# A change to a kernel

A Trainium2 kernel in raw Bass. Each change is traced through the code before it is run; then its result is given, and at the end why.

## The inputs

From the reference program:

~~~python
D_MODEL = 1024
BATCH = 1
SEQ = 256
DEPTH = 2
GRID_W = 64
CTX_LEN = 256
D_MIX = D_MODEL
HEAD_DIM = 64
ATT_W = D_MIX // 2
N_HEADS = ATT_W // HEAD_DIM
N_KV_HEADS = 2
GQA_GROUP = N_HEADS // N_KV_HEADS
KV_W = N_KV_HEADS * HEAD_DIM
CONV_W = D_MIX // 4
FOUR_W = D_MIX - ATT_W - CONV_W
FOUR_HEADS = 4
FOUR_HEAD_DIM = FOUR_W // FOUR_HEADS
CONV_K = 31
WINDOW = 128
BLOCK = 128
ROPE_BASE = 10000.0
EPS = 1e-6
NEG_INF = -1e30
SPLITS = (ATT_W, KV_W, KV_W, ATT_W, CONV_W, CONV_W, CONV_W, FOUR_W, FOUR_W)
IN_W = ATT_W + 2 * KV_W + ATT_W + 3 * CONV_W + 2 * FOUR_W
DEPTH_2 = 1
ROPE_THETA = 10000.0
RMS_EPS = 1e-6
Q_BLOCK = 128
A_HEADS = 8
A_KV_HEADS = 2
IDX_HEADS = 4
IDX_DIM = 64
TOPK_MAX = 256
B_PATTERNS = ((128, 1), (512, 4), (2048, 16))
B_N_GROUPS = 3
B_HEADS = 8
MEM_LEN = 256
M_HEADS = 4
M_HEAD_DIM = 128
BRANCH_WIDTH = 512
N_BRANCHES = 3
MOE_GROUPS = 4
EXPERTS_PER_GROUP = 4
N_EXPERTS = 16
MOE_TOPK = 2
EXPERT_HIDDEN = 512
IN_WIDTH = 6212
def setup_inputs(seed=0):
    out = dict(first_inputs(seed))
    for name, value in second_inputs(seed + 1).items():
        if name != "x":
            out[name + "_2"] = value
    return out
def setup_inputs(seed=0):
    import zlib
    import numpy as np
    out = dict(_drawn_inputs(seed))
    spreads = {}
    factors = {'attn_sink': 8.0,
     'conv_b': 3.333,
     'conv_ln_g': 4.75,
     'conv_ln_b': 3.989,
     'b_four': 4.503,
     'g_mem_2': 8.0,
     'b_gate_2': 2.725,
     'b_group_2': 29.84,
     'b_sub_2': 43.792,
     'g_final_2': 7.774,
     'g_ffn_2': 6.942}
    for name, (base, spread) in spreads.items():
        noise = np.random.default_rng([zlib.crc32(name.encode()), seed]).standard_normal(out[name].shape)
        drawn = base * np.exp(spread * noise) if base else spread * noise
        out[name] = jnp.asarray(drawn.astype(out[name].dtype))
    for name, factor in factors.items():
        out[name] = (out[name] * factor).astype(out[name].dtype)
    return out
~~~

## The kernel

This version passes the check below. Parts that the changes do not touch are left out, as marked.

~~~python
from contextlib import ExitStack
import numpy as np
import concourse.bass as bass
from concourse import mybir
ALU = mybir.AluOpType
ACT = mybir.ActivationFunctionType
AX = mybir.AxisListType
F32 = mybir.dt.float32
P = 128
D = 1024
KT = D // P
SEQ = 256
TT = SEQ // P
DEPTH = 2
# ... lines 15 to 17 left out
N_EXP, EPG, TOPK = 16, 4, 64
# ... lines 19 to 22 left out
IN1 = 20
# ... lines 24 to 26 left out
AT = {AQ + i: i for i in range(5)} | {IQ + i: 5 + i for i in range(3)} | {BQ + i: 8 + i for i in range(24)} \
    | {MQ + i: 32 + i for i in range(4)} | {MK + i: 36 + i for i in range(4)}
ADA = 24
N_HEAD_BLOCKS = DEPTH * (ADA + IN1 + KT) + IN2 + 8 + ADA + 12 + KT
# ... lines 31 to 38 stand in the diff
                  ("g_mix", 8), ("g_mem", 8), ("g_ffn", 8), ("g_final", 8), ("b_gate", 24),
                  ("conv_w0", 62), ("conv_w1", 62), ("conv_b0", 2), ("conv_b1", 2), ("ln_g0", 2), ("ln_g1", 2),
                  ("ln_b0", 2), ("ln_b1", 2), ("b_four0", 2), ("b_four1", 2), ("sink", 16), ("b_route", 20),
                  ("eps", 1)]:
    COL[_name] = (_n, _n + _w)
    _n += _w
# ... lines 45 to 51 stand in the diff
C1 = {}
_n = 0
for _name, _w in [("rot", 128), ("cos", 256), ("sin", 256), ("dft0", 512), ("dft1", 512), ("bc", 128), ("bs", 128),
                  ("band0", 512), ("band1", 512)]:
# ... lines 56 to 60 left out
for _name, _w in [("rot", 128), ("cos", 256), ("sin", 256), ("dil0", 384), ("dil1", 768), ("zero", 256),
                  ("causal0", 128), ("causal1", 256)]:
# ... lines 63 to 65 left out
def constants():
    f = np.float32
    c0, c1, c2 = np.zeros((P, N_C0), f), np.zeros((P, N_C1), f), np.zeros((P, N_C2), f)
    i = np.arange(P)
    c0[:, slice(*C0["ident"])] = np.eye(P)
# ... lines 71 to 76 stand in the diff
        freq = f(10000.0) ** (-np.arange(half, dtype=f) / f(half))
        ang = (pos_of[i // (2 * half) % 2][:, tok].astype(f) * freq[d % half][:, None]).astype(f)
        c[:, slice(*table["cos"])] = np.cos(ang)
        c[:, slice(*table["sin"])] = np.sin(ang)
# ... lines 81 to 94 left out
    same = (i[:, None] // HD) == (i[None, :] // HD)
# ... lines 96 to 108 left out
def build(nc, w_stream, x_in, mem_in, cols_in, wfour_in, wsmall_in, c0_in, c1_in, c2_in, out):
    ctx = ExitStack()
    with ctx:
        def sb(name, shape):
            return ctx.enter_context(nc.sbuf_tensor(name, shape, F32))
        def sem(name):
            return ctx.enter_context(nc.semaphore(name))
        ring = sb("ring", [P, SLOTS, UNIT, KT * P])
        X = sb("X", [P, 2, KT, SEQ])
        H = sb("H", [P, 2, KT, SEQ])
# ... lines 119 to 122 left out
        RI = sb("RI", [P, 512])
        MOD = sb("MOD", [P, DEPTH, ADA, 2])
        GS = sb("GS", [P, KT, 2])
        SC = sb("SC", [P, KT, 2])
# ... lines 127 to 130 left out
        S = sb("S", [P, 2, 772])
        PT = sb("PT", [P, 2, 768])
        SQ = sb("SQ", [P, 2, 512])
        RT = sb("RT", [P, 2, SEQ])
        c0 = sb("c0", [P, N_C0])
# ... lines 136 to 141 stand in the diff
        CM = sb("CM", [P, TT, N_EXP])
        P1 = PR.rearrange("p (t s) n -> p t s n", s=2)
        YB = Y.rearrange("p (t s) n -> p t s n", s=2)
        U = UN[:, 0:1144].rearrange("p (t s n) -> p t s n", t=2, s=2)
        CV = UN[:, 1144:2168].rearrange("p (t s n) -> p t s n", t=2, s=2)
# ... lines 147 to 152 left out
        AVT = UN[:, 3072:3328].rearrange("p (t n) -> p t n", t=TT)
        MVT = UN[:, 3328:4352].rearrange("p (t n) -> p t n", t=TT)
        X1 = X[:, 1, :, :].rearrange("p k n -> p (k n)")
        DS = X1[:, 0:512].rearrange("p (t n) -> p t n", t=TT)
# ... lines 157 to 166 stand in the diff
        unit_in = [sem(f"unit_in{i}") for i in range(SLOTS)]
        unit_free = sem("unit_free")
        cols_in_s, x_in_s, consts_in, mem_in_s, c2_in_s, out_s = (
            sem(n) for n in ("cols_in", "x_in", "consts_in", "mem_in", "c2_in", "out_stored"))
        lin_ready, lin_taken = sem("lin_ready"), sem("lin_taken")
        aux_ready, aux_taken = sem("aux_ready"), sem("aux_taken")
        scores_ready, scores_taken = sem("scores_ready"), sem("scores_taken")
        bias_ready, probs_ready, sink_in = (sem(n) for n in ("bias_ready", "probs_ready", "sink_in"))
        silu_c, sinks_ready, pads_ready = sem("silu_c"), sem("sinks_ready"), sem("pads_ready")
        sq_ready, sq_used = sem("sq_ready"), sem("sq_used")
        dve_step = sem("dve_step")
        roped, conv_done, conv_sq, conv_norm, conv_act = (
            sem(n) for n in ("roped", "conv_done", "conv_sq", "conv_norm", "conv_act"))
        idx_mask, merged, gains_ready = sem("idx_mask"), sem("merged"), sem("gains_ready")
# ... lines 181 to 190 stand in the diff
        def t0(name):
            return c0[:, slice(*C0[name])]
        def t1(name):
            return cb[:, slice(*C1[name])]
# ... lines 195 to 239 left out
        turn = {}
        T_LAST = {}
        V_TURN = {}
        block = ctx.enter_context(nc.Block())
# ... lines 244 to 250 stand in the diff
                    pe.wait_ge(lin_taken, n - 1)
                at["lin"] += 1
                if key is not None:
                    turn[key] = n
                return lin[n % 2]
            def aux_bank(key=None):
                n = at["aux"]
                if n >= 2:
                    pe.wait_ge(aux_taken, n - 1)
                at["aux"] += 1
# ... lines 261 to 281 stand in the diff
                for k in range(KT):
                    pe.wait_ge(sq_ready, at["sq"] * KT + k + 1)
                    m = mm(bank[:, 0:ns * SEQ], t0("ones_d"), SQ[:, k % 2, 0:ns * SEQ], start=k == 0, stop=k == KT - 1)
# ... lines 285 to 293 stand in the diff
                mm(aux_bank(("rot", key))[:, 0:SEQ], cb[:, 0:P], src, start=True, stop=True).then_inc(aux_ready, 1)
            def turn_tile(key, n_done, v, n):
                pe.wait_ge(lin_taken, n_done + 1)
                bank = aux_bank(("turn", key))
                for j in range(n):
                    m = tr(bank[:, j * P:(j + 1) * P], SQ[:, v % 2, j * P:(j + 1) * P], t0("ident"))
                m.then_inc(aux_ready, 1)
            def attention(name):
                items = STAGES[name]
                for i in range(len(items) + 2):
# ... lines 304 to 324 left out
                    if i >= 2:
                        it, g = items[i - 2], first[name] + i - 2
                        pe.wait_ge(lin_taken, T_LAST[g] + 1)
# ... lines 328 to 332 left out
                        m.then_inc(aux_ready, 1)
            def outputs_turned(name, key, base, ns):
                pe.wait_ge(aux_taken, V_TURN[first[name] + len(STAGES[name]) - 1] + 1)
                for j in range(4):
                    bank = aux_bank((key, j))
# ... lines 338 to 350 stand in the diff
                    n = 512 if both else 256
                    bank = lin_bank((L, t))
                    product(bank[:, 0:n], (lambda k: H[:, 0:2, k, :]) if both else (lambda k: H[:, 0, k, :]),
                            (lambda k: pe.wait_ge(shifted[L], 2 * k + 2)) if t == 0 else None).then_inc(lin_ready, 1)
# ... lines 355 to 448 left out
            pe.wait_ge(aux_taken, turn["turn", ("in2", MV + 3)] + 1)
# ... lines 450 to 456 left out
            for mp in range(4):
                for t in (2 * mp, 2 * mp + 1):
                    for b in range(3):
                        bank = lin_bank(("gate", t, b))
                        product(bank[:, 0:SEQ], lambda k: H[:, 0, k, :]).then_inc(lin_ready, 1)
# ... lines 462 to 474 stand in the diff
                product(bank[:, 0:SEQ], lambda k: H[:, 1, k, :],
                        (lambda k: pe.wait_ge(merged, k + 1)) if t == 0 else None).then_inc(aux_ready, 1)
            mean_square("ffn", 1)
            bank = aux_bank("route")
            for tt in range(TT):
                for k in range(KT):
                    pe.wait_ge(normed["ffn"], k + 1)
# ... lines 482 to 527 stand in the diff
            for k in range(KT):
                pe.wait_ge(sq_ready, at["sq"] * KT + k + 1)
                m = mm(bank[:, 0:SEQ], t0("ones_d"), SQ[:, k % 2, 0:SEQ], start=k == 0, stop=k == KT - 1)
                m.then_inc(lin_ready if k == KT - 1 else sq_used, 1)
        @block.sync
        def _(sp):
            def load(u, slot):
                src = w_stream[u] if isinstance(u, int) else w_stream[bass.ds(u, 1)].rearrange("u p b n -> (u p) b n")
                sp.dma_start(ring[:, slot, :, :], src).then_inc(unit_in[slot], 16)
# ... lines 537 to 539 left out
            with sp.Fori(1, rounds) as r:
                for slot in range(SLOTS):
                    sp.wait_ge(unit_free, SLOTS * r + slot - SLOTS + 1)
                    load(SLOTS * r + slot, slot)
# ... lines 544 to 549 stand in the diff
        @block.scalar
        def _(act):
            fn = nc.scalar.activation
            at = {"lin": 0, "sq": 0}
            def take():
                n = at["lin"]
                at["lin"] += 1
                act.wait_ge(lin_ready, n + 1)
                return lin[n % 2]
            def squares(name, src, ns, ready):
                for k in range(KT):
                    ready(k)
                    if k >= 2:
                        act.wait_ge(sq_used, (KT - 1) * at["sq"] + k - 1)
# ... lines 564 to 568 left out
            def attention(name):
                items = STAGES[name]
                sinks = sum(x["sink"] is not None for n_, its in STAGES.items() for x in its if first[n_] < first[name])
                for i in range(len(items) + 1):
# ... lines 573 to 583 left out
                    if i >= 1:
                        it, g = items[i - 1], first[name] + i - 1
                        if g >= 2:
                            act.wait_ge(aux_ready, V_TURN[g - 2] + 1)
                        for a in range(0, it["w"], 512):
                            b = min(a + 512, it["w"])
                            fn(PT[:, g % 2, a:b], take()[:, 0:b - a], ACT.Copy).then_inc(lin_taken, 1)
            act.dma_start(cols[:, :], cols_in).then_inc(cols_in_s, 16)
            act.dma_start(X[:, :, :, :], x_in).then_inc(x_in_s, 16)
            act.dma_start(c0[:, :], c0_in).then_inc(consts_in, 16)
            act.dma_start(cb[:, :], c1_in).then_inc(consts_in, 16)
            act.dma_start(wfour[:, :, :, :], wfour_in).then_inc(consts_in, 16)
# ... lines 596 to 602 stand in the diff
                last = (lambda k: None) if layer == 0 else (lambda k: act.wait_ge(aux_taken, turn["l0", "out", k] + 1))
# ... lines 604 to 609 stand in the diff
                        fn(H[:, s, k, :], H[:, s, k, :], ACT.Identity, bias=MOD[:, layer, k, s:s + 1]).then_inc(shifted[L], 1)
                v = 0
                for t in range(IN1):
                    n = 2 if layer == 0 or t in (KK, VV) else 1
                    bank = take()[:, 0:n * SEQ]
                    if t == VV or FU <= t < GA:
                        if v >= 2:
                            act.wait_ge(aux_ready, turn["turn", (L, FU + v - 3 if v > 2 else VV)] + 1)
                        fn(SQ[:, v % 2, 0:n * SEQ], bank, ACT.Copy).then_inc(lin_taken, 1)
                        v += 1
                    else:
                        f = ACT.Sigmoid if t < CA else ACT.Silu if t >= GA else ACT.Copy
                        fn(P1[:, t, 0:n, :], bank, f).then_inc(lin_taken, 1)
                n = ns * SEQ
                fn(RS[:, 0:n], take()[:, 0:n], ACT.Sqrt, bias=col("eps")).then_inc(lin_taken, 1)
                act.wait_ge(conv_norm, layer + 1)
                for t in range(2):
# ... lines 627 to 633 stand in the diff
            act.dma_start(X[:, 1, :, :], mem_in).then_inc(mem_in_s, 16)
            squares("mix", lambda k: X[:, 0, k, :], 1, lambda k: act.wait_ge(normed["fin1"], k + 1))
            squares("mem", lambda k: X[:, 1, k, :], 1, lambda k: act.wait_ge(mem_in_s, 16))
            v = 0
            turned = [AV] + list(range(BV, MQ)) + list(range(MV, MV + 4))
            for t in range(MV + 4):
                bank = take()[:, 0:SEQ]
                if t in turned:
                    if v >= 2:
                        act.wait_ge(aux_ready, turn["turn", ("in2", turned[v - 2])] + 1)
                    fn(SQ[:, v % 2, 0:SEQ], bank, ACT.Copy).then_inc(lin_taken, 1)
                    v += 1
                else:
                    fn(PR[:, AT[t], :], bank, ACT.Copy).then_inc(lin_taken, 1)
            for name in "abm":
                attention(name)
            for t in range(KT):
# ... lines 651 to 668 stand in the diff
                fn(SQ[:, k % 2, 0:SEQ], X[:, 0, k, :], ACT.Square).then_inc(sq_ready, 1)
            act.wait_ge(lin_ready, at["lin"] + 1)
            fn(RS[:, 0:SEQ], lin[0][:, 0:SEQ], ACT.Sqrt, bias=col("eps")).then_inc(lin_taken, 1)
        @block.gpsimd
        def _(pool):
# ... lines 674 to 684 left out
        def _(dve):
            v = nc.vector
            at = {"aux": 0, "step": 0}
            def step(ins):
                at["step"] += 1
                ins.then_inc(dve_step, 1)
                return at["step"]
            def after(n):
                dve.wait_ge(dve_step, n)
            def take(key=None):
                n = at["aux"]
                assert key is None or turn[key] == n, (key, turn[key], n)
                at["aux"] += 1
                dve.wait_ge(aux_ready, n + 1)
                return aux[n % 2]
            def norm(name, src, dst, gain, ns):
                n = ns * SEQ
                dve.wait_ge(lin_taken, turn[name] + 1)
                after(step(v.reciprocal(RI[:, 0:n], RS[:, 0:n])))
                for k in range(KT):
                    for s in range(ns):
                        v.scalar_tensor_tensor(out=dst(k, s), in0=src(k, s), scalar=gain(k, s), in1=RI[:, s * SEQ:(s + 1) * SEQ],
# ... lines 707 to 713 stand in the diff
            def gains(layer, n):
                after(n)
                for s in range(2):
                    n = step(v.scalar_tensor_tensor(out=GS[:, :, s], in0=MOD[:, layer, KT:2 * KT, s], scalar=1.0,
# ... lines 718 to 720 left out
            def rope(key, x, cos, sin):
# ... lines 722 to 724 left out
                v.tensor_tensor(RT[:, b, :], bank[:, 0:SEQ], sin, ALU.mult).then_inc(aux_taken, 1)
# ... lines 726 to 752 left out
            for layer in range(DEPTH):
                L = f"l{layer}"
# ... lines 755 to 762 left out
                last = {}
# ... lines 764 to 766 left out
                def conv(n_taps):
                    for _ in range(min(n_taps, len(taps))):
# ... lines 769 to 771 left out
                        if k == 0:
                            ins = v.tensor_scalar(CV[:, t, 0:ns, :], u, w, col(f"conv_b{layer}", t), ALU.mult, ALU.add)
                        else:
                            ins = v.scalar_tensor_tensor(out=CV[:, t, 0:ns, :], in0=u, scalar=w, in1=CV[:, t, 0:ns, :],
# ... lines 776 to 794 left out
                for t in range(2):
                    ins = v.tensor_tensor(CV[:, t, 0:ns, :], CV[:, t, 0:ns, :], bank[:, 0:n].rearrange("p (s n) -> p s n", s=ns), ALU.subtract)
                ins.then_inc(aux_taken, 1)
                dve.wait_ge(aux_taken, at["aux"])
                for t in range(2):
                    ins = v.tensor_tensor(SQ[:, t, 0:n].rearrange("p (s n) -> p s n", s=ns), CV[:, t, 0:ns, :], CV[:, t, 0:ns, :], ALU.mult)
# ... lines 801 to 806 left out
                for t in range(2):
                    ins = v.tensor_tensor(CV[:, t, 0:ns, :], CV[:, t, 0:ns, :], RI[:, 0:n].rearrange("p (s n) -> p s n", s=ns), ALU.mult)
# ... lines 809 to 827 left out
                for t in range(KT):
                    bank = take((L, "out", t))
                    for s in range(ns):
                        ins = v.scalar_tensor_tensor(out=X[:, s, t, :], in0=bank[:, s * SEQ:(s + 1) * SEQ],
# ... lines 832 to 842 left out
            for t in range(MV + 4):
                key = ("in2", t)
                if t == AV:
                    v.tensor_copy(AVT[:, :, :], take(("turn", key))[:, 0:SEQ].rearrange("p (t n) -> p t n", t=TT)).then_inc(aux_taken, 1)
# ... lines 847 to 858 left out
                if t == BQ + 1:
                    rounds = []
                    for tt in range(TT):
# ... lines 862 to 864 left out
                        for h in range(4):
                            a = h % 2 * 512 + h // 2 * w
                            ins = v.tensor_scalar(RL[:, h, 0:w], sc[:, s % 2, a:a + w], 0.0, IW[:, tt, h:h + 1], ALU.max, ALU.mult)
# ... lines 868 to 880 left out
                if t == BQ + 1 + TOPK // 8:
                    for tt in range(TT):
                        w = P * (tt + 1)
                        after(step(v.tensor_scalar(MA[:, tt, 0:w], DS[:, tt, 0:w], GONE, NEG, ALU.not_equal, ALU.mult)))
                        ins = v.tensor_tensor(MA[:, tt, 0:w], MA[:, tt, 0:w], t2(f"causal{tt}"), ALU.add)
# ... lines 886 to 910 left out
            for tt in range(TT):
                r = RO[:, tt, :]
                ins = v.tensor_tensor(r[:, 0:20], bank[:, 20 * tt:20 * tt + 20], col("b_route", 0, 20), ALU.add)
# ... lines 914 to 917 left out
            def link(ins):
                after(step(ins))
# ... lines 920 to 937 left out
            v.memset(RO[:, 0, 92:93], 0.0).then_inc(route_a, 1)
            for tt in range(TT):
                r = RO[:, tt, :]
                dve.wait_ge(route_b, tt + 1)
                link(v.tensor_scalar(r[:, 56:57], r[:, 26:27], 1.0, r[:, 25:26], ALU.add, ALU.mult))
                link(v.reciprocal(r[:, 57:58], r[:, 56:57]))
                link(v.tensor_scalar(r[:, 58:59], r[:, 26:27], r[:, 57:58], None, ALU.mult))
                link(v.tensor_scalar(r[:, 60:64], r[:, 48:52], r[:, 57:58], None, ALU.mult))
                link(v.scalar_tensor_tensor(out=r[:, 60:64], in0=r[:, 52:56], scalar=r[:, 58:59], in1=r[:, 60:64],
# ... lines 947 to 976 stand in the diff
def per_feature(v):
    return v.reshape(-1, P).T
def kernel(**inputs):
    import concourse.bacc as bacc
# ... lines 981 to 983 left out
    o = np.cumsum([0, 512, 128, 128, 512, 256, 256, 256, 256, 256])
    q, k, v, ga, ca, cbb, gc, fu, gf = (np.arange(o[i], o[i + 1]) for i in range(9))
    in1 = np.concatenate([cbb, ca, k, v, q[grouped], fu, ga, gc, gf])
# ... lines 987 to 994 stand in the diff
    for mp in range(4):
        stream += [gates[b * KT + t][None] for t in (2 * mp, 2 * mp + 1) for b in range(3)]
# ... lines 997 to 1007 stand in the diff
    put("c", np.stack([per_feature(a["c"][0]), per_feature(a["c_ctx"])], 2).reshape(P, 16))
    for name in ("final_g",):
        put(name, per_feature(a[name]))
    for name, key in (("g_mix", "g_mix_2"), ("g_mem", "g_mem_2"), ("g_ffn", "g_ffn_2"), ("b_gate", "b_gate_2")):
# ... lines 1012 to 1029 left out
    c0, c1, c2 = constants()
    nc = bacc.Bacc("TRN2", target_bir_lowering=False, num_devices=1)
    arrays, args = {}, []
    for name, x in (("w_stream", w_stream), ("x_in", x_in), ("mem_in", mem_in), ("cols_in", cols), ("wfour_in", wfour),
                    ("wsmall_in", small), ("c0_in", c0), ("c1_in", c1), ("c2_in", c2)):
        arrays[name] = np.ascontiguousarray(x)
        args.append(nc.dram_tensor(name, x.shape, F32, kind="ExternalInput").ap())
    args.append(nc.dram_tensor("out", (P, KT, SEQ), F32, kind="ExternalOutput").ap())
# ... lines 1038 to 1041 left out
~~~

## The check

Each version is built for the chip and then run in the instruction-level simulator with its race detector on. The run must end, and the outputs must be finite and agree with the reference within bounds. A version can fail by a data race, a semaphore race, a deadlock, NaN or inf, wrong values, a read of memory that it has not written, or a refusal by the build. The simulator fills memory that was never written with NaN and refuses most reads of bytes that still belong to an earlier tile.

## Change 1, to the kernel above

~~~diff
--- before.py
+++ after.py
@@ -31,8 +31,13 @@
 PADDED = N_HEAD_BLOCKS + N_HEAD_BLOCKS % 2
 UNIT = 2
 SLOTS = 6
-EXP_UNITS = 6
-N_UNITS = PADDED // UNIT + N_EXP * EXP_UNITS
+BASE = PADDED // UNIT
+PAIR_UNITS = 12
+PAIRS = N_EXP // 2
+N_UNITS = BASE + PAIRS * PAIR_UNITS
+CAP = 64
+PASSES = SEQ // CAP
+EC = PASSES * N_EXP + 2
 COL = {}
 _n = 0
 for _name, _w in [("c", 16), ("b_ada0", 24), ("b_ada1", 24), ("norm_g0", 8), ("norm_g1", 8), ("final_g", 8),
@@ -45,7 +50,7 @@
 N_COL = _n
 C0 = {}
 _n = 0
-for _name, _w in [("ident", 128), ("ones_d", 128), ("ones_c", 128), ("tri", 256)]:
+for _name, _w in [("ident", 128), ("ones_d", 128), ("ones_c", 128), ("tri", 256), ("iota", CAP)]:
     C0[_name] = (_n, _n + _w)
     _n += _w
 N_C0 = _n
@@ -71,6 +76,7 @@
     c0[:, slice(*C0["ones_d"])] = 1.0 / D
     c0[:, slice(*C0["ones_c"])] = 1.0 / CONV_W
     c0[:, slice(*C0["tri"])] = np.concatenate([(i[:, None] < i[None, :]), np.ones((P, P))], 1)
+    c0[:, slice(*C0["iota"])] = np.arange(CAP)
     tok = np.arange(SEQ)
     def rope(c, table, half, pos_of):
         d = i % (2 * half)
@@ -136,6 +142,7 @@
         cb = sb("cb", [P, N_C1])
         wfour = sb("wfour", [P, DEPTH, 2, 256])
         wsmall = sb("wsmall", [P, KT, 24])
+        NP = ctx.enter_context(nc.sbuf_tensor("NP", [P, 1], mybir.dt.int32))
         IW = sb("IW", [P, TT, 8])
         M8 = sb("M8", [P, TT, 8])
         RO = sb("RO", [P, TT, 96])
@@ -157,10 +164,19 @@
         MA = X1[:, 512:1024].rearrange("p (t n) -> p t n", t=TT)
         RL = X1[:, 1024:2048].rearrange("p (h n) -> p h n", h=4)
         E1 = PR.rearrange("p t n -> p (t n)")
-        SG = E1[:, 0:512].rearrange("p (b n) -> p b n", b=2)
-        HI = E1[:, 512:1536].rearrange("p (k n) -> p k n", k=4)
-        CW = E1[:, 1536:1792]
-        DG = E1[:, 1792:2048].rearrange("p (t n) -> p t n", t=TT)
+        TK = E1[:, 0:2048].rearrange("p (t n) -> p t n", t=TT)
+        TE = E1[:, 2048:3072].rearrange("p (k n) -> p k n", k=KT)
+        SG = E1[:, 3072:3584]
+        HS = E1[:, 3584:4096]
+        HT = E1[:, 4096:4608].rearrange("p (k n) -> p k n", k=4)
+        YS = E1[:, 4608:5632]
+        SEL = E1[:, 5632:5888].rearrange("p (t n) -> p t n", t=TT)
+        SW = E1[:, 5888:6144].rearrange("p (t n) -> p t n", t=TT)
+        SWT = E1[:, 6144:6400]
+        PX = E1[:, 6400:6400 + TT * EC].rearrange("p (t n) -> p t n", t=TT)
+        CX = E1[:, 6600:6600 + TT * EC].rearrange("p (t n) -> p t n", t=TT)
+        MK1 = E1[:, 6800:6832].rearrange("p (t n) -> p t n", t=TT)
+        CN = E1[:, 6832:6840]
         lin = [ctx.enter_context(nc.psum_tensor(f"lin{i}", [P, 512], F32)) for i in range(2)]
         aux = [ctx.enter_context(nc.psum_tensor(f"aux{i}", [P, 512], F32)) for i in range(2)]
         sc = ctx.enter_context(nc.psum_tensor("sc", [P, 2, 1024], F32))
@@ -181,10 +197,11 @@
         NORMS = ["l0", "l1", "fin1", "mix", "mem", "ffn", "fin2"]
         normed = {n: sem(f"normed_{n}") for n in NORMS}
         shifted = {n: sem(f"shifted_{n}") for n in ("l0", "l1")}
-        route_a, route_b = sem("route_logits"), sem("route_exp")
-        e_diag, e_cwp, e_cw, e_a, e_b, e_sg, e_hid, e_out, e_acc, e_pe = (
-            sem(n) for n in ("e_diag", "e_cw_sum", "e_cw", "e_first", "e_second", "e_silu", "e_hidden",
-                             "e_out", "e_added", "e_hidden_used"))
+        route_a, route_b, places_from = sem("route_logits"), sem("route_exp"), sem("places_from")
+        (e_first, e_third, e_silu, e_hidden, e_turned, e_hid_in, e_gathered, e_te_in, e_y, e_y_lo, e_y_hi, e_sel, e_sw,
+         e_swt, e_swt_in, e_out, e_added, pairs_in) = (sem(n) for n in (
+             "e_first", "e_third", "e_silu", "e_hidden", "e_turned", "e_hid_in", "e_gathered", "e_te_in", "e_y", "e_y_lo",
+             "e_y_hi", "e_sel", "e_sw", "e_swt", "e_swt_in", "e_out", "e_added", "pairs_in"))
         def col(name, i=0, n=1):
             a = COL[name][0] + i
             return cols[:, a:a + n]
@@ -244,7 +261,7 @@
         @block.tensor
         def _(pe):
             mm, tr = nc.tensor.matmul, nc.tensor.transpose
-            at = {"lin": 0, "aux": 0, "block": 0, "step": 0, "sq": 0}
+            at = {"lin": 0, "aux": 0, "block": 0, "sq": 0, "owed": 0, "open": 0}
             def lin_bank(key=None):
                 n = at["lin"]
                 if n >= 2:
@@ -261,21 +278,32 @@
                 if key is not None:
                     turn[key] = n
                 return aux[n % 2]
+            def frees(m):
+                if at["owed"]:
+                    at["owed"] -= 1
+                    m.then_inc(unit_free, 1)
+            def unit_of_weights():
+                u = at["block"] // UNIT
+                at["block"] += UNIT
+                at["owed"], at["open"] = at["owed"] + at["open"], 0
+                pe.wait_ge(unit_in[u % SLOTS], 16 * (u // SLOTS + 1))
+                return ring[:, u % SLOTS, :, :].rearrange("p b (k n) -> p (b k) n", n=512)
             def block_of_weights():
                 b = at["block"]
                 at["block"] += 1
                 u = b // UNIT
                 if b % UNIT == 0:
                     pe.wait_ge(unit_in[u % SLOTS], 16 * (u // SLOTS + 1))
-                return ring[:, u % SLOTS, b % UNIT, :].rearrange("p (k m) -> p k m", m=P), b % UNIT == 0 and b > 0
+                    at["owed"], at["open"] = at["owed"] + at["open"], 1
+                return ring[:, u % SLOTS, b % UNIT, :].rearrange("p (k m) -> p k m", m=P)
             def product(dst, rhs, wait_k=None):
-                w, frees = block_of_weights()
+                w = block_of_weights()
                 for k in range(KT):
                     if wait_k:
                         wait_k(k)
                     m = mm(dst, w[:, k, :], rhs(k), start=k == 0, stop=k == KT - 1)
-                    if k == 0 and frees:
-                        m.then_inc(unit_free, 1)
+                    if k < KT - 1:
+                        frees(m)
                 return m
             def mean_square(name, ns):
                 bank = lin_bank(name)
@@ -285,9 +313,28 @@
                     m.then_inc(lin_ready if k == KT - 1 else sq_used, 1)
                 at["sq"] += 1
             def modulation(layer):
-                bank = lin_bank(("ada", layer))
+                for r in range(2):
+                    bank = lin_bank(("ada", layer, r))
+                    for half in range(2):
+                        w = [unit_of_weights() for _ in range(3)]
+                        for k in range(4):
+                            for j in range(3):
+                                m = mm(bank[32 * j:32 * j + 2, :], SC[:, 4 * half + k, :], w[j][:, k, :],
+                                       start=half == 0 and k == 0, stop=half == 1 and k == 3)
+                                if half == 0 or k < 3 or j < 2:
+                                    frees(m)
+                        if half == 0:
+                            at["owed"] += 3
+                    m.then_inc(lin_ready, 1)
+                    at["owed"] += 3
+                bank = None
+                for r in range(2):
+                    pe.wait_ge(lin_taken, turn["ada", layer, r] + 1)
+                bank = lin_bank(("mod", layer))
                 for t in range(ADA):
-                    m = product(bank[:, 2 * t:2 * t + 2], lambda k: SC[:, k, :])
+                    r, j, c = t // 12, t // 4 % 3, t % 4
+                    q = slice(32 * j, 32 * j + 2)
+                    m = tr(bank[:, 2 * t:2 * t + 2], S[q, r, 1 + c * P:1 + (c + 1) * P], t0("ident")[q, 32 * j:32 * j + 2])
                 m.then_inc(lin_ready, 1)
             def rotate(key, src, n_done):
                 pe.wait_ge(lin_taken, n_done + 1)
@@ -338,13 +385,15 @@
                     for t in range(ns * TT):
                         m = tr(bank[:, t * P:(t + 1) * P], O[:, base + t, j * P:(j + 1) * P], t0("ident"))
                     m.then_inc(aux_ready, 1)
+            pe.wait_ge(consts_in, 4 * 16)
+            mean_square("l0", 2)
             pe.wait_ge(silu_c, 1)
             modulation(0)
-            pe.wait_ge(consts_in, 4 * 16)
             for layer in range(DEPTH):
                 L = f"l{layer}"
                 ns = 2 if layer == 0 else 1
-                mean_square(L, 2)
+                if layer:
+                    mean_square(L, 2)
                 later, v = None, 0
                 for t in range(IN1):
                     both = layer == 0 or t in (KK, VV)
@@ -462,13 +511,13 @@
                 if mp == 0:
                     pe.wait_ge(aux_taken, turn["om", 3] + 1)
                 for b in range(3):
-                    w, frees = block_of_weights()
+                    w = block_of_weights()
                     for i in range(2):
                         bank = aux_bank(("branch", 2 * mp + i, b))
                         for k in range(4):
                             m = mm(bank[:, 0:SEQ], w[:, 4 * i + k, :], Y[:, 4 * b + k, :], start=k == 0, stop=k == 3)
-                            if frees and i == 0 and k == 0:
-                                m.then_inc(unit_free, 1)
+                            if k < 3:
+                                frees(m)
                         m.then_inc(aux_ready, 1)
             for t in range(KT):
                 bank = aux_bank(("out2", t))
@@ -482,46 +531,88 @@
                     m = mm(bank[:, 20 * tt:20 * tt + 20], H[:, 0, k, tt * P:(tt + 1) * P], wsmall[:, k, 0:20],
                            start=k == 0, stop=k == KT - 1)
             m.then_inc(aux_ready, 1)
+            for tt in range(TT):
+                for half in range(2):
+                    bank = lin_bank()
+                    for k in range(4):
+                        m = tr(bank[:, k * P:(k + 1) * P], H[:, 0, 4 * half + k, tt * P:(tt + 1) * P], t0("ident"))
+                    m.then_inc(lin_ready, 1)
+            pe.wait_ge(places_from, 1)
+            bank = aux_bank("places")
+            one, before = t0("tri")[:, P:2 * P], t0("tri")[:, 0:P]
+            mm(bank[:, 0:16], before, MK1[:, 0, :], start=True, stop=True)
+            mm(bank[:, 16:32], before, MK1[:, 1, :], start=True, stop=False)
+            mm(bank[:, 16:32], one, MK1[:, 0, :], start=False, stop=True)
+            mm(bank[:, 32:48], one, MK1[:, 0, :], start=True, stop=False)
+            mm(bank[:, 32:48], one, MK1[:, 1, :], start=False, stop=True).then_inc(aux_ready, 1)
+            def gather():
+                for half in range(2):
+                    for k in range(4):
+                        for tt in range(TT):
+                            a = 4 * half + k
+                            m = mm(sc[:, 0, a * P:(a + 1) * P], TK[:, tt, a * P:(a + 1) * P], SEL[:, tt, :],
+                                   start=tt == 0, stop=tt == TT - 1)
+                    m.then_inc(e_gathered, 1)
+            def scatter(i):
+                pe.wait_ge(e_y_lo, i + 1)
+                pe.wait_ge(e_y_hi, i + 1)
+                pe.wait_ge(e_swt_in, i + 1)
+                for q in range(4):
+                    if q >= 2:
+                        pe.wait_ge(e_added, 4 * i + q - 1)
+                    for b in range(2):
+                        a = 2 * q + b
+                        m = mm(sc[:, 1, q % 2 * 512 + b * SEQ:q % 2 * 512 + (b + 1) * SEQ], YS[:, a * P:(a + 1) * P], SWT,
+                               start=True, stop=True)
+                    m.then_inc(e_out, 1)
             pe.wait_ge(aux_taken, at["aux"])
             pe.wait_ge(lin_taken, at["lin"])
-            base = PADDED // UNIT
-            pe.sem_inc(e_cwp, 1)
-            with pe.Fori(0, N_EXP) as e:
+            pe.wait_ge(e_sel, 1)
+            gather()
+            assert at["owed"] == 0
+            at["owed"] = 1
+            pe.wait_ge(pairs_in, 1)
+            n_pairs = pe.value_load(NP[0:1, 0:1], min_val=PAIRS, max_val=PAIRS * PASSES)
+            with pe.Fori(0, n_pairs) as i:
                 def unit(j):
-                    u = base + j
-                    pe.wait_ge(unit_in[u % SLOTS], 16 * (u // SLOTS + 1) + 16 * e)
-                    return ring[:, u % SLOTS, :, :]
-                pe.wait_ge(e_diag, e + 1)
+                    u = BASE + j
+                    pe.wait_ge(unit_in[u % SLOTS], 16 * (u // SLOTS + 1) + 16 * (PAIR_UNITS // SLOTS) * i)
+                    return ring[:, u % SLOTS, :, :].rearrange("p b (k n) -> p (b k) n", n=512)
+                def both(bank, left, n_k, j0, done):
+                    for half in range(n_k // 4):
+                        w = [unit(j0 + 2 * half + x) for x in range(2)]
+                        for k in range(4):
+                            for x in range(2):
+                                c = slice(x * CAP, (x + 1) * CAP)
+                                last = 4 * half + k == n_k - 1
+                                m = mm(bank[c, :], left[:, 4 * half + k, c], w[x][:, k, :], start=half + k == 0, stop=last)
+                                if not (last and x == 1):
+                                    frees(m)
+                        at["owed"] += 2
+                    m.then_inc(done, 1)
+                for half in range(2):
+                    pe.wait_ge(e_te_in, 2 * i + half + 1)
+                both(lin[0], TE, KT, 0, e_first)
+                both(lin[1], TE, KT, 4, e_third)
+                scatter(i)
+                pe.wait_ge(e_sel, i + 2)
+                gather()
+                pe.wait_ge(e_hidden, i + 1)
+                for k in range(4):
+                    m = tr(aux[0][:, k * P:(k + 1) * P], HS[:, k * P:(k + 1) * P], t0("ident"))
+                m.then_inc(e_turned, 1)
+                pe.wait_ge(e_hid_in, i + 1)
+                both(aux[1], HT, 4, 8, e_y)
+                both(aux[0], HT, 4, 10, e_y)
+                pe.wait_ge(e_sw, i + 1)
+                pe.wait_ge(e_added, 4 * i + 4)
                 for tt in range(TT):
-                    m = mm(sc[:, 0, tt * P:(tt + 1) * P], t0("tri")[:, P:2 * P], DG[:, tt, :], start=True, stop=True,
-                           skip_group_check=True)
-                m.then_inc(e_cwp, 1)
-                for t in range(4):
-                    w = unit(t).rearrange("p b (k m) -> p b k m", m=P)
-                    pe.wait_ge(e_sg, 4 * e + max(t - 1, 0) + 1)
-                    for k in range(KT):
-                        m = mm(lin[t % 2][:, 0:SEQ], w[:, 0, k, :], H[:, 0, k, :], start=k == 0, stop=k == KT - 1)
-                        if k == 0:
-                            m.then_inc(unit_free, 1)
-                    m.then_inc(e_a, 1)
-                    pe.wait_ge(e_hid, 4 * e + max(t - 1, 0) + 1)
-                    for k in range(KT):
-                        m = mm(aux[t % 2][:, 0:SEQ], w[:, 1, k, :], H[:, 0, k, :], start=k == 0, stop=k == KT - 1)
-                    m.then_inc(e_b, 1)
-                pe.wait_ge(e_hid, 4 * e + 5)
-                pe.wait_ge(e_acc, 4 * e + 1)
-                pe.wait_ge(e_cw, e + 1)
-                for j in range(2):
-                    w = unit(4 + j).rearrange("p b (i k m) -> p b i k m", m=P, i=2)
-                    for b in range(2):
-                        mp = 2 * j + b
-                        for i in range(2):
-                            for k in range(4):
-                                m = mm(sc[:, mp // 2, mp % 2 * 512 + i * SEQ:mp % 2 * 512 + (i + 1) * SEQ], w[:, b, i, k, :],
-                                       HI[:, k, :], start=k == 0, stop=k == 3, skip_group_check=True)
-                                if b == 0 and i == 0 and k == 0:
-                                    m.then_inc(unit_free, 1)
-                        m.then_inc(e_out, 1)
+                    m = tr(sc[:, 1, 512 + tt * P:512 + (tt + 1) * P], SW[:, tt, :], t0("ident"))
+                    if tt == 0:
+                        frees(m)
+                m.then_inc(e_swt, 1)
+                assert at["owed"] == 1
+            scatter(n_pairs)
             bank = lin[0]
             turn["fin2"] = at["lin"]
             at["lin"] += 1
@@ -544,6 +635,13 @@
             for u in range(rounds * SLOTS, N_UNITS):
                 sp.wait_ge(unit_free, u - SLOTS + 1)
                 load(u, u % SLOTS)
+            sp.wait_ge(pairs_in, 1)
+            n_pairs = sp.value_load(NP[0:1, 0:1], min_val=PAIRS, max_val=PAIRS * PASSES)
+            with sp.If(n_pairs > PAIRS):
+                with sp.Fori(PAIRS, n_pairs) as i:
+                    for j in range(PAIR_UNITS):
+                        sp.wait_ge(unit_free, BASE + PAIR_UNITS * i + j - SLOTS + 1)
+                        load(BASE + PAIR_UNITS * (i % PAIRS) + j, (BASE + j) % SLOTS)
             sp.wait_ge(normed["fin2"], KT)
             sp.dma_start(out, H[:, 0, :, :]).then_inc(out_s, 16)
             sp.wait_ge(out_s, 16)
@@ -596,7 +694,14 @@
             act.dma_start(wsmall[:, :, :], wsmall_in).then_inc(consts_in, 16)
             act.wait_ge(cols_in_s, 16)
             fn(SC.rearrange("p k s -> p (k s)"), col("c", 0, 16), ACT.Silu).then_inc(silu_c, 1)
-            fn(MOD[:, 0, :, :].rearrange("p t s -> p (t s)"), take()[:, 0:2 * ADA], ACT.Copy).then_inc(lin_taken, 1)
+            def modulation(layer):
+                for r in range(2):
+                    bank = take()
+                    for j in range(3):
+                        q = slice(32 * j, 32 * j + 2)
+                        m = fn(S[q, r, 1:513], bank[q, :], ACT.Copy)
+                    m.then_inc(lin_taken, 1)
+                fn(MOD[:, layer, :, :].rearrange("p t s -> p (t s)"), take()[:, 0:2 * ADA], ACT.Copy).then_inc(lin_taken, 1)
             for layer in range(DEPTH):
                 L = f"l{layer}"
                 ns = 2 if layer == 0 else 1
@@ -604,6 +709,8 @@
                 if layer == 0:
                     act.wait_ge(x_in_s, 16)
                 squares(L, lambda k: X[:, 0:2, k, :], 2, last)
+                if layer == 0:
+                    modulation(0)
                 for k in range(KT):
                     for s in range(2):
                         act.wait_ge(normed[L], 2 * k + s + 1)
@@ -627,7 +734,7 @@
                     v_ = CV[:, t, 0:ns, :]
                     fn(v_, v_, ACT.Silu, bias=col(f"ln_b{layer}", t), scale=col(f"ln_g{layer}", t)).then_inc(conv_act, 1)
                 if layer == 0:
-                    fn(MOD[:, 1, :, :].rearrange("p t s -> p (t s)"), take()[:, 0:2 * ADA], ACT.Copy).then_inc(lin_taken, 1)
+                    modulation(1)
                 attention(L)
             squares("fin1", lambda k: X[:, 0, k, :], 1, lambda k: act.wait_ge(aux_taken, turn["l1", "out", k] + 1))
             act.dma_start(cb[:, 0:N_C2], c2_in).then_inc(c2_in_s, 16)
@@ -651,18 +758,31 @@
                 for b in range(3):
                     fn(PR[:, 3 * t + b, :], take()[:, 0:SEQ], ACT.Sigmoid, bias=col("b_gate", b * KT + t)).then_inc(lin_taken, 1)
             squares("ffn", lambda k: X[:, 0, k, :], 1, lambda k: act.wait_ge(aux_taken, turn["out2", k] + 1))
+            for tt in range(TT):
+                for half in range(2):
+                    fn(TK[:, tt, 512 * half:512 * half + 512], take()[:, :], ACT.Copy).then_inc(lin_taken, 1)
             act.wait_ge(route_a, 1)
             for tt in range(TT):
                 r = RO[:, tt, :]
                 fn(r[:, 44:48], r[:, 0:4], ACT.Exp, bias=r[:, 24:25], accum_out=r[:, 25:26])
                 fn(r[:, 26:27], r[:, 27:28], ACT.Exp, bias=r[:, 28:29]).then_inc(route_b, 1)
-            act.sem_inc(e_sg, 1)
-            with act.Fori(0, N_EXP) as e:
-                for t in range(4):
-                    act.wait_ge(e_a, 4 * e + t + 1)
-                    act.wait_ge(e_hid, 4 * e + max(t - 1, 0) + 1)
-                    fn(SG[:, t % 2, :], lin[t % 2][:, 0:SEQ], ACT.Silu).then_inc(e_sg, 1)
-            act.wait_ge(e_acc, 4 * N_EXP + 1)
+            act.wait_ge(pairs_in, 1)
+            n_pairs = act.value_load(NP[0:1, 0:1], min_val=PAIRS, max_val=PAIRS * PASSES)
+            def gathered(n):
+                for half in range(2):
+                    act.wait_ge(e_gathered, 2 * n + half + 1)
+                    fn(TE[:, 4 * half:4 * half + 4, :].rearrange("p k n -> p (k n)"), sc[:, 0, half * 512:(half + 1) * 512],
+                       ACT.Copy).then_inc(e_te_in, 1)
+            gathered(0)
+            with act.Fori(0, n_pairs) as i:
+                act.wait_ge(e_first, i + 1)
+                fn(SG, lin[0][:, :], ACT.Silu).then_inc(e_silu, 1)
+                gathered(i + 1)
+                act.wait_ge(e_turned, i + 1)
+                fn(HT.rearrange("p k n -> p (k n)"), aux[0][:, :], ACT.Copy).then_inc(e_hid_in, 1)
+                act.wait_ge(e_y, 2 * i + 1)
+                fn(YS[:, 0:512], aux[1][:, :], ACT.Copy).then_inc(e_y_lo, 1)
+            act.wait_ge(e_added, 4 * n_pairs + 4)
             for k in range(KT):
                 if k >= 2:
                     act.wait_ge(sq_used, (KT - 1) * at["sq"] + k - 1)
@@ -707,7 +827,7 @@
                                                op0=ALU.mult, op1=ALU.mult).then_inc(normed[name], 1)
                 dve.wait_ge(normed[name], ns * KT)
             def modulation(layer):
-                dve.wait_ge(lin_taken, turn["ada", layer] + 1)
+                dve.wait_ge(lin_taken, turn["mod", layer] + 1)
                 for s in range(2):
                     n = step(v.tensor_tensor(MOD[:, layer, :, s], MOD[:, layer, :, s], col(f"b_ada{layer}", 0, ADA), ALU.add))
                 return n
@@ -947,30 +1067,66 @@
                                             op0=ALU.mult, op1=ALU.add))
                 for g in range(4):
                     link(v.tensor_scalar(CM[:, tt, 4 * g:4 * g + 4], r[:, 60:64], r[:, 32 + g:33 + g], None, ALU.mult))
-            dve.sem_inc(e_hid, 1)
-            dve.sem_inc(e_acc, 1)
-            with dve.Fori(0, N_EXP) as e:
-                dve.wait_ge(e_cwp, e + 1)
+            link(v.tensor_scalar(MK1.rearrange("p t n -> p (t n)"), CM.rearrange("p t n -> p (t n)"), 0.0, None, ALU.is_gt))
+            link(v.memset(PX[:, :, :], -1.0))
+            link(v.memset(CX[:, :, :], 0.0))
+            v.memset(SWT, 0.0).then_inc(e_swt_in, 1)
+            v.memset(YS[:, 0:512], 0.0).then_inc(e_y_lo, 1)
+            v.memset(YS[:, 512:1024], 0.0).then_inc(e_y_hi, 1)
+            v.memset(RO[:, 0, 93:94], 0.0).then_inc(places_from, 1)
+            bank = take("places")
+            for tt in range(TT):
+                link(v.scalar_tensor_tensor(out=RO[:, tt, 0:16], in0=bank[:, 16 * tt:16 * tt + 16], scalar=1.0,
+                                            in1=MK1[:, tt, :], op0=ALU.add, op1=ALU.mult))
+            link(v.tensor_reduce(CN[:, 0:1], bank[:, 32:48], AX.X, ALU.max))
+            for n in range(1, PASSES):
+                link(v.tensor_scalar(CN[:, n:n + 1], CN[:, 0:1], float(CAP * n), float(PAIRS), ALU.is_gt, ALU.mult))
+            link(v.tensor_scalar(CN[:, 1:2], CN[:, 1:2], CN[:, 2:3], CN[:, 3:4], ALU.add, ALU.add))
+            v.tensor_scalar(NP[:, :], CN[:, 1:2], float(PAIRS), None, ALU.add).then_inc(pairs_in, 1)
+            for n in range(PASSES):
                 for tt in range(TT):
-                    ins = v.tensor_scalar(DG[:, tt, :], t0("ident"), CM[:, tt, bass.ds(e, 1)], None, ALU.mult)
-                ins.then_inc(e_diag, 1)
-                dve.wait_ge(e_cwp, e + 2)
-                v.tensor_copy(CW, sc[:, 0, 0:SEQ]).then_inc(e_cw, 1)
-                dve.wait_ge(e_cw, e + 1)
-                for t in range(4):
-                    dve.wait_ge(e_sg, 4 * e + t + 2)
-                    v.tensor_tensor(SG[:, t % 2, :], SG[:, t % 2, :], CW, ALU.mult).then_inc(e_pe, 1)
-                    dve.wait_ge(e_b, 4 * e + t + 1)
-                    dve.wait_ge(e_pe, 4 * e + t + 1)
-                    v.tensor_tensor(HI[:, t, :], aux[t % 2][:, 0:SEQ], SG[:, t % 2, :], ALU.mult).then_inc(e_hid, 1)
-                for mp in range(4):
-                    dve.wait_ge(e_out, 4 * e + mp + 1)
-                    x = X[:, 0, 2 * mp:2 * mp + 2, :].rearrange("p k n -> p (k n)")
-                    v.tensor_tensor(x, sc[:, mp // 2, mp % 2 * 512:mp % 2 * 512 + 512], x, ALU.add).then_inc(e_acc, 1)
-                dve.wait_ge(e_acc, 4 * e + 5)
+                    c = slice(N_EXP * n, N_EXP * (n + 1))
+                    step(v.tensor_scalar(PX[:, tt, c], RO[:, tt, 0:16], float(-1 - CAP * n), None, ALU.add))
+                    link(v.tensor_copy(CX[:, tt, c], CM[:, tt, :]))
+            dve.wait_ge(pairs_in, 1)
+            v.memset(RO[:, 0, 94:95], 0.0).then_inc(aux_taken, 1)
+            n_pairs = dve.value_load(NP[0:1, 0:1], min_val=PAIRS, max_val=PAIRS * PASSES)
+            def slots(dst, n, weight, done):
+                for tt in range(TT):
+                    for x in range(2):
+                        w = CX[:, tt, bass.ds(2 * n + x, 1)] if weight else None
+                        ins = v.tensor_scalar(dst[:, tt, x * CAP:(x + 1) * CAP], t0("iota"), PX[:, tt, bass.ds(2 * n + x, 1)], w,
+                                              ALU.is_equal, *([ALU.mult] if weight else []))
+                ins.then_inc(done, 1)
+            def add_outputs(n):
+                for q in range(4):
+                    dve.wait_ge(e_out, 4 * n + q + 1)
+                    x = X[:, 0, 2 * q:2 * q + 2, :].rearrange("p k n -> p (k n)")
+                    v.tensor_tensor(x, sc[:, 1, q % 2 * 512:q % 2 * 512 + 512], x, ALU.add).then_inc(e_added, 1)
+            slots(SEL, 0, False, e_sel)
+            with dve.Fori(0, n_pairs) as i:
+                dve.wait_ge(e_gathered, 2 * i + 2)
+                slots(SEL, i + 1, False, e_sel)
+                slots(SW, i, True, e_sw)
+                dve.wait_ge(e_silu, i + 1)
+                dve.wait_ge(e_third, i + 1)
+                v.tensor_tensor(HS, lin[1][:, :], SG, ALU.mult).then_inc(e_hidden, 1)
+                add_outputs(i)
+                dve.wait_ge(e_y, 2 * i + 2)
+                v.tensor_copy(YS[:, 512:1024], aux[0][:, :]).then_inc(e_y_hi, 1)
+                dve.wait_ge(e_swt, i + 1)
+                v.tensor_copy(SWT, sc[:, 1, 512:512 + SEQ]).then_inc(e_swt_in, 1)
+                dve.wait_ge(e_added, 4 * i + 4)
+            add_outputs(n_pairs)
+            dve.wait_ge(e_added, 4 * n_pairs + 4)
             plain("fin2", X[:, 0], H[:, 0], "g_final")
 def tiles_of(w, n):
     return w.reshape(KT, P, n, P).transpose(2, 1, 0, 3).reshape(n, P, KT * P)
+def rows_of(w):
+    return w.reshape(4, P, 512).transpose(1, 0, 2).reshape(P, 4 * 512)
+def ada_of(w):
+    return np.stack([rows_of(w[h * 512:(h + 1) * 512, (3 * r + j) * 512:(3 * r + j + 1) * 512])
+                     for r in range(2) for h in range(2) for j in range(3)])
 def pairs_of(w):
     n = w.shape[1] // 256
     return w.reshape(4, P, n, 2, P).transpose(2, 1, 3, 0, 4).reshape(n, P, KT * P)
@@ -987,8 +1143,11 @@
     o = np.cumsum([0, 512, 128, 128, 256, 64, 4, 1536, 1536, 1536, 512])
     aq, ak, av, iq, ik, iw, bq, bk, bv, mq = (np.arange(o[i], o[i + 1]) for i in range(10))
     in2 = np.concatenate([aq[grouped], ak, av, iq, ik, ik, bq, bk, bv, mq])
-    stream = [tiles_of(a["w_ada"][0], ADA), tiles_of(a["w_in"][0][:, in1], IN1), tiles_of(a["w_ada"][1], ADA),
-              tiles_of(a["w_out"][0], KT), tiles_of(a["w_in"][1][:, in1], IN1), tiles_of(a["w_out"][1], KT),
+    def units(*blocks):
+        b = np.concatenate(blocks)
+        return b.reshape(len(b) // UNIT, UNIT, P, KT * P).transpose(0, 2, 1, 3).reshape(-1, P, UNIT * KT * P)
+    head = [ada_of(a["w_ada"][0]), units(tiles_of(a["w_in"][0][:, in1], IN1)), ada_of(a["w_ada"][1])]
+    stream = [tiles_of(a["w_out"][0], KT), tiles_of(a["w_in"][1][:, in1], IN1), tiles_of(a["w_out"][1], KT),
               tiles_of(a["w_in_2"][0][:, in2], IN2), tiles_of(a["w_mem_kv_2"][0], 8)]
     gates = tiles_of(a["w_gate_2"][0], ADA)
     branches = [pairs_of(a["w_branch_2"][0, b]) for b in range(3)]
@@ -997,11 +1156,12 @@
         stream += [branches[b][mp][None] for b in range(3)]
     stream.append(tiles_of(a["w_out_2"][0], KT))
     stream.append(np.zeros((PADDED - N_HEAD_BLOCKS, P, KT * P), np.float32))
-    for e in range(N_EXP):
-        w1, w3 = tiles_of(a["w1_2"][0, e], 4), tiles_of(a["w3_2"][0, e], 4)
-        stream.append(np.stack([w1, w3], 1).reshape(8, P, KT * P))
-        stream.append(pairs_of(a["w2_2"][0, e]))
-    w_stream = np.concatenate(stream).reshape(N_UNITS, UNIT, P, KT * P).transpose(0, 2, 1, 3)
+    tail = []
+    for e in range(0, N_EXP, 2):
+        for w in (a["w1_2"][0], a["w3_2"][0]):
+            tail += [rows_of(w[e + x, h * 512:(h + 1) * 512]) for h in range(2) for x in range(2)]
+        tail += [rows_of(a["w2_2"][0, e + x][:, n * 512:(n + 1) * 512]) for n in range(2) for x in range(2)]
+    w_stream = np.concatenate(head + [units(*stream), np.stack(tail)]).reshape(N_UNITS, P, UNIT, KT * P)
     cols = np.zeros((P, N_COL), np.float32)
     def put(name, x):
         cols[:, slice(*COL[name])] = x
~~~

### Trace

1. Hunks, in order.
 - Constants: `BASE`, `PAIR_UNITS = 12`, `PAIRS = 8`, `CAP = 64`, `PASSES = 4`, `EC = 66`; `iota` is added to c0.
 - SBUF: `NP` (int32, [P,1]) is added, and views TK to CN are laid over `PR`.
 - Semaphores: the expert set is replaced, with `places_from` and `pairs_in` new.
 - PE: `frees` counting, `modulation` through S, H transposes, places, gather/scatter and the pair loop.
 - SP: a second loop for passes beyond the first.
 - ACT: `modulation`, the TK copies and its own pair loop.
 - DVE: places, slots and its own pair loop.
 - Host: `rows_of`, `ada_of` and a new stream order.

2. Stream size. The host's `in2` columns give IN2 = 4+1+1+3+24+12+4 = 49, so N_HEAD_BLOCKS = 104+49+8+24+12+8 = 205, PADDED = 206, BASE = 103, N_UNITS = 199. Host: 12+10+12 head units, then 8+20+8+49+8+36+8+1 = 138 blocks = 69 units, making 103. The tail is 8·12 = 96. The `reshape(N_UNITS, P, UNIT, KT * P)` therefore fits.

3. Is the `ada_of` order what PE consumes? Unit (r,h,j) holds rows h·512 and columns (3r+j)·512. PE multiplies `SC[:, 4 * half + k, :]` by `w[j][:, k, :]` into rows 32j..32j+1. Block t = 12r+4j+c reads `S[q, r, 1 + c * P:...]`; t=23 gives r=1, j=2, c=3, columns 385..512, inside the written 1:513. They agree.

4. Do the freed units balance? r=0 half 0 frees none and then owes 3. Half 1 frees units 0-2, r=1 half 0 frees 3-5, and r=1 half 1 frees 6-8. Unit 6 needs `unit_free` 1 and unit 9 needs 4; both are met beforehand. Unit 12 needs 7 and 9 are free. At modulation(1), block 44 is even and `open` of unit 21 passes into `owed`. The last unit opened is 102 at block 204, whose product clears `owed`, so `assert at["owed"] == 0` holds and the manual 1 stands for unit 102.

5. Pair loop frees: 1 and 2 in lin[0], 2 and 2 in lin[1], 2 in aux[1], 2 in aux[0], 1 on the transpose: 12 in all, ending with owed 1, as the assert demands. Unit j=8 needs j=2 freed, which happens in lin[1] half 0; j=10 needs j=4, freed in lin[1] half 1. Each slot receives two units per trip, matching `16 * (PAIR_UNITS // SLOTS) * i`. SP's extra loop waits at `BASE + 12i + j - 5` and uses the same slot residue.

6. Lin counts. l0: mean square is 0, ada 1 and 2, mod 3. ACT takes in that order, `squares` then `modulation(0)`; the tail of `squares` is left out but the bank order requires its take. DVE waits `turn["mod", layer]`. ACT takes four TK banks where PE fills four, before `route_a`, so PE reaches `places` without a cycle. PE now waits `consts_in` 64 before the first use of `ones_d`.

7. S reuse by modulation. S is written by ACT and read by PE only after `lin_taken` of both ada turns; ACT's MOD copy waits for those transposes, and attention follows. The left-out lines hold the sink writes; column 0 is untouched by `1:513`.

8. Do transposes from row strips 0, 32 and 64 into one bank collide? K is 2, so blocks t=3 and t=4 use different row tiles with the same output bank and quadrants, at disjoint columns. The Trainium skill states in its PSUM page that different row tiles may not access one bank at once, and nothing waits between these transposes. On silicon this is a real exposure. Whether the simulator overlaps PE instructions by row tile is not shown; the skill's TensorE page says matmuls start and complete in program order. This remains open as a risk.

9. Interleaved groups: `bank[c, :]` with c = 0:64 and 64:128, each with its own start. The PSUM page makes the zero region bank × quadrants written, so the second start clears quadrants 2-3 only. Modulation's rows 0, 32 and 64 lie in three quadrants. Gather, scatter and places complete each group before the next start in the bank.

10. Places: `before` is i<j, giving an exclusive prefix; the second token tile adds tile 0's total. RO = (place+1)·mask and PX = that −1−64n: unrouted entries are negative and never equal iota. Column 2i+x equals 16·(i//8)+2(i%8)+x. The last lookahead, i+1=32, reads 64 and 65, filled with −1. CN gives 0, 8, 16 or 24 extra pairs, so n_pairs lies in 8..32. Bounds: CX ends at 6732 and CN at 6840; AT needs 40 tiles of PR, 10240 columns.

11. First use of the expert buffers. PE's gather waits `lin_taken` (TK) and `e_sel` 1. SWT and YS are memset before scatter(0), each raising its semaphore to 1. `places_from` follows linked MK1. aux "places" is released after `pairs_in`, behind all bank reads.

12. Loop trip i, orderings.
 - gather(i+1) overwrites sc half 0 after PE waited `e_te_in` 2i+2.
 - TE is rewritten after `e_gathered` 2i+3, behind both TE products.
 - SEL is rewritten after `e_gathered` 2i+2.
 - lin[0] is reused after `e_hidden` i+1, which follows `e_silu`.
 - aux[0] for HS transposes: scatter(i) waited `e_y_hi` i+1, the copy of trip i−1.
 - YS and SWT are rewritten after `e_y` and `e_swt`, behind scatter(i) on PE.

13. sc half 1: q=2 waits `e_added` 4i+1 and q=3 waits 4i+2. The SW transpose into bank 3 waits 4i+4. The next scatter's q=1 into that bank waits `e_swt_in` i+2 after DVE's copy. X adds are separated by the final `e_added` wait. No bank has two unordered users.

14. Deadlock by hand at i=0: PE lin[0], lin[1], scatter q0 and q1; then it needs `e_added` 1. DVE has `e_gathered` 2, writes SEL and SW, waits `e_silu` 1 and `e_third` 1, and adds. ACT then does gathered(1), HT and YS. At the last trip scatter(n_pairs) needs `e_y_lo` n+1, supplied. ACT's `e_added` 4n+4 matches 4·(n+1) adds.

15. Operand legality: DVE reads at most one PSUM tensor per instruction; pointer scalars are fp32 pairs; GpSimd gains nothing. `value_load` reads NP after `pairs_in` on each engine. SBUF grows by about 260 bytes; the total cannot be formed.

16. Weighing. Counts, slots and semaphores all close. The riskiest access is the set of row-strip transposes in step 8; a second, smaller risk is the builder's treatment of `i % PAIRS`, and the groups without `skip_group_check`, which no printed line decides. PE order and the `lin_taken` waits close what the printed lines can close for the transposes. The forecast is that it passes.

Verdict before the run: it passes the check (chance of passing: 73 in 100).

### Result

The version failed with a data race.

~~~text
PsumBankConflict: PSUM bank conflict (core 0): PE WRITE(lin1) and the earlier PE WRITE(lin1) both use PSUM bank 1, partitions 0-31, and nothing orders them: the earlier instruction is PE instruction #60 and engine PE is only synchronized with PE instructions through #56. PSUM collision: two Tensor Engine matmuls from different row tiles (stationary operands at SBUF partitions 0 and 32, tiling mode 32x128) write the same PSUM bank quadrant (partitions 0-127 and 0-127) without ordering. The PE array runs different row tiles of one tiling mode concurrently; on trn2 this is NRT error 1004 (PSUM_COLLISION) at 4 or more fp32 columns per matmul and silently wrong sums at 1-2 columns.
Prior Instruction I-137 :  PE Matmult out=[dt.float32@lin1_set+6:[[512, 128], [1, 2]]] in=[dt.float32@c0_set:[[704, 2], [1, 2]], dt.float32@S_set+385:[[1544, 2], [1, 128]]] start_tensor_calc=True stop_tensor_calc=True is_transpose=True tile_size=(32, 128) tile_position=(0, 0) 
Current Instruction I-138 :  PE Matmult out=[dt.float32@lin1_set+8:[[512, 128], [1, 2]]] in=[dt.float32@c0_set+22560:[[704, 2], [1, 2]], dt.float32@S_set+49409:[[1544, 2], [1, 128]]] start_tensor_calc=True stop_tensor_calc=True is_transpose=True tile_size=(32, 128) tile_position=(32, 0) 
~~~

## Trying a fix

Step 8 found it: PE #60 (I-137, `lin1` column 6, t=3) reads `S` from partition 0; I-138 (column 8, t=4) from partition 32. PE is synchronized only through #56, before these transposes. Among these transposes into one bank, each change of row strip needs a completion wait or an explicit drain; none was supplied.

~~~diff
--- before.py
+++ after.py
@@ -199,4 +199,5 @@
         shifted = {n: sem(f"shifted_{n}") for n in ("l0", "l1")}
         route_a, route_b, places_from = sem("route_logits"), sem("route_exp"), sem("places_from")
+        mod_rows = sem("mod_rows")
         (e_first, e_third, e_silu, e_hidden, e_turned, e_hid_in, e_gathered, e_te_in, e_y, e_y_lo, e_y_hi, e_sel, e_sw,
          e_swt, e_swt_in, e_out, e_added, pairs_in) = (sem(n) for n in (
@@ -332,8 +333,13 @@
                     pe.wait_ge(lin_taken, turn["ada", layer, r] + 1)
                 bank = lin_bank(("mod", layer))
-                for t in range(ADA):
-                    r, j, c = t // 12, t // 4 % 3, t % 4
+                for j in range(3):
                     q = slice(32 * j, 32 * j + 2)
-                    m = tr(bank[:, 2 * t:2 * t + 2], S[q, r, 1 + c * P:1 + (c + 1) * P], t0("ident")[q, 32 * j:32 * j + 2])
+                    for r in range(2):
+                        for c in range(4):
+                            t = 12 * r + 4 * j + c
+                            m = tr(bank[:, 2 * t:2 * t + 2], S[q, r, 1 + c * P:1 + (c + 1) * P], t0("ident")[q, 32 * j:32 * j + 2])
+                    if j < 2:
+                        m.then_inc(mod_rows, 1)
+                        pe.wait_ge(mod_rows, 2 * layer + j + 1)
                 m.then_inc(lin_ready, 1)
             def rotate(key, src, n_done):
~~~

The eight transposes of one strip run together, and PE waits for their last before the next strip. `mod_rows` reaches 2 in layer 0 and 4 in layer 1, so each wait is met by the transpose just issued. All 24 blocks keep their columns, and the last still raises `lin_ready` alone. No memory is added. The remaining risk is a later fault in the pair loop, which the first run never reached. Chance of passing: 77 in 100.

The patched version passed the check.

The pass confirms the missing order between row strips of `lin1`, though the patched version was not run on a chip. The two waits per `modulation` cure the fault, and the change's other parts stay. PE's call for layer 1 stands in left-out lines, so the forecast's "4 in layer 1" rests on it. The pass does not prove each other hunk alone.

## Why change 1 failed

The deciding rule is in the Trainium skill's PSUM page: different row tiles may not write one bank at once, and software must order them. Before the change `modulation` went through `product`, whose operands span all 128 partitions, so it had a single row tile. A chip would be exposed too: the message gives silently wrong sums at one or two fp32 columns per matmul, and each transpose here writes two.

The trace in hindsight. Step 8 found the pair, "blocks t=3 and t=4 use different row tiles with the same output bank", cited the rule and noted that "nothing waits between these transposes". It then left the finding open "as a risk" beside the remark that matmuls "start and complete in program order".

That order does not prevent overlap. The Trainium skill's TensorE page has tiles of different row groups running concurrently, with starts about 4 ns apart. Both the loop and the rule were available before the run.

Step 16 is false where it rests the transposes on "PE order and the `lin_taken` waits": those waits come before the bank is taken and order nothing inside it, and PE order does not keep row tiles apart. It named the transposes the riskiest access and still forecast a pass with that lack of ordering unanswered. Step 13's "No bank has two unordered users" holds for the sc half 1 that it examines, but not for lin1 under the transposes of step 8.

Recounting steps 2, 4, 5, 6 and 10 gives the same numbers. The patched version keeps the `i % PAIRS` and the groups without `skip_group_check` of step 16, so they stopped nothing in that check.

To carry over. When TensorE operands start at different 32-partition strips, list the row tile, PSUM bank and quadrants of every two writes that have no completion wait between them, adjacent or not. Where the row tiles differ within one tiling mode and a bank × quadrant is shared, add a completion wait or an explicit drain, or give each row tile its own bank. Program order on the PE queue does not supply that order, even for disjoint columns under this checker.
